# A change to a kernel

A Trainium2 kernel in raw Bass for eight cores. Each change is traced through the code before it is run; then its result is given, and at the end why.

## The inputs

From the reference program:

~~~python
D_MODEL = 1024
BATCH = 4
SEQ = 8192
DEPTH = 1
CHUNK = 64
MIX_WIDTH = D_MODEL
CONV_WIDTH = MIX_WIDTH // 2
CONV_GROUPS = 8
CONV_K = 3
GMLP_WIDTH = MIX_WIDTH - CONV_WIDTH
GMLP_HEADS = 8
GMLP_HEAD_DIM = GMLP_WIDTH // GMLP_HEADS
GMLP_BLOCK = 128
D_FF = 4 * D_MODEL
IN_PROJ = 3 * CONV_WIDTH + 2 * GMLP_WIDTH
EPS = 1e-6
kernel_name = "hybrid_conv_gmlp_parallel_block"
def setup_inputs(seed: int = 0) -> dict:
    key = jax.random.key(seed)
    ks = jax.random.split(key, 16)
    f32 = jnp.float32
    nrm = lambda k, shape, scale: (jax.random.normal(k, shape, f32) * scale)
    return {
        "x": jax.random.normal(ks[0], (BATCH, SEQ, D_MODEL), f32),
        "norm1_g": 1.0 + nrm(ks[1], (DEPTH, D_MODEL), 0.02),
        "w_in": nrm(ks[2], (DEPTH, D_MODEL, IN_PROJ), D_MODEL ** -0.5),
        "conv_w": nrm(ks[3], (DEPTH, CONV_WIDTH, CONV_K), CONV_K ** -0.5),
        "gmlp_ln_g": 1.0 + nrm(ks[4], (DEPTH, GMLP_WIDTH), 0.02),
        "gmlp_ln_b": nrm(ks[5], (DEPTH, GMLP_WIDTH), 0.02),
        "gmlp_ws": nrm(ks[6], (DEPTH, GMLP_HEADS, GMLP_BLOCK, GMLP_BLOCK), GMLP_BLOCK ** -0.5),
        "gmlp_bs": 1.0 + nrm(ks[7], (DEPTH, GMLP_HEADS, GMLP_BLOCK), 0.02),
        "out_norm_conv_g": 1.0 + nrm(ks[8], (DEPTH, CONV_WIDTH), 0.02),
        "out_norm_gmlp_g": 1.0 + nrm(ks[9], (DEPTH, GMLP_WIDTH), 0.02),
        "w_out": nrm(ks[10], (DEPTH, MIX_WIDTH, D_MODEL), MIX_WIDTH ** -0.5),
        "norm2_g": 1.0 + nrm(ks[11], (DEPTH, D_MODEL), 0.02),
        "w_up": nrm(ks[12], (DEPTH, D_MODEL, D_FF), D_MODEL ** -0.5),
        "w_down": nrm(ks[13], (DEPTH, D_FF, D_MODEL), D_FF ** -0.5),
        "final_g": 1.0 + nrm(ks[14], (D_MODEL,), 0.02),
    }
~~~

## The kernel

This version passes the check below. Parts that the changes do not touch are left out, as marked.

~~~python
import contextlib
import itertools
import numpy as np
import concourse.bass as bass
import concourse.mybir as mybir
from concourse.bass_utils import run_bass_kernel_spmd
F32 = mybir.dt.float32
BF16 = mybir.dt.bfloat16
ALU = mybir.AluOpType
AF = mybir.ActivationFunctionType
NCORES = 8
D = 1024
# ... lines 13 to 15 left out
MT = 512
# ... lines 17 to 28 left out
    def wait_ge(self, sem, value):
        if value > self.had.get(id(sem), 0):
            self.e.wait_ge(sem, value)
            self.had[id(sem)] = value
def step(work, n=1):
    for _ in itertools.islice(work, n):
        pass
def sum_counts():
    order = [("ya", 0), ("yb", 0), ("n2", 0), ("n2", 1), ("n1", 2), ("fn", 0)]
    for g in range(1, NGRP):
        a, b = 2 * g, 2 * g + 1
        order += [("n1", b), ("ya", a), ("yb", a), ("ya", b), ("yb", b), ("n2", a), ("n2", b), ("fn", a - 1)]
        if g < NGRP - 1:
            order.append(("n1", a + 2))
# ... lines 43 to 49 left out
def root_counts():
    order = []
    for g in range(NGRP):
        a, b = 2 * g, 2 * g + 1
        order += [("ya", a), ("yb", a), ("ya", b), ("yb", b)]
# ... lines 55 to 59 left out
def build_program():
# ... lines 61 to 84 left out
    with es:
# ... lines 86 to 89 left out
        X = [sb(f"X{i}", [128, 8, MT], F32) for i in range(3)]
# ... lines 91 to 114 left out
        LNS = sb("LNS", [128, 3, 4], F32)
        LNM = sb("LNM", [128, 4, 2], F32)
# ... lines 117 to 152 left out
        s_lns = sem("v_sums")
        s_lnm = sem("v_variance")
        s_lnr = sem("v_rstd")
        s_lnb = sem("v_bias")
# ... lines 157 to 165 left out
        s_yn = [sem(f"yn_done{h}") for h in range(2)]
# ... lines 167 to 171 left out
        s_dv = sem("dve_own")
# ... lines 173 to 175 left out
        def ybuf(m, which):
            if m < 2 and which == "b":
                return X[2][:, 4 * m:4 * m + 4, :]
            return YA if (m == 0 or (m > 1 and which == "a")) else YB
# ... lines 180 to 193 left out
        def yn_value(m, which, c):
            return 8 * (m // 2) + (4 if which == "b" else 0) + c + 1
        def at_value(m, p, fc):
            return 32 * (m // 2) + 8 * p + fc + 1
        def root_unused(q, i):
            for (k, m), j in ROOTS.items():
                if j == i - 2 and k == "fn":
                    q.wait_ge(s_fn, 8 * m + 8)
                elif j == i - 2 and k[0] == "y":
                    q.wait_ge(s_yn[m % 2], yn_value(m, k[1], 3))
# ... lines 204 to 207 left out
        def _(e):
# ... lines 209 to 242 left out
            def stat(key, m):
                i, _sq, ad, n = SUMS[key, m]
                ps, done = take((key, m), SB)
                q.wait_ge(s_ad, ad + n - 1)
                ones = ONESE if n == 4 else ONESD
                e.matmul(ps[:, :], lhsT=ones[:, :], rhs=SSUM[i % 2][:, :], start=True, stop=True).then_inc(done, 1)
            def stat_le(m):
                if m < 2:
                    q.wait_ge(s_ss, m + 1)
                    src = SSUM[m]
                else:
                    src = SSUM[SUMS["n1", m][0] % 2]
                ps, done = take(("le", m), SB)
                for t in range(4):
                    ins = e.matmul(ps[:, HW * t:HW * (t + 1)], lhsT=src[:, 128 * t:128 * (t + 1)],
                                   rhs=ONESD[:, 0:HW], start=True, stop=True)
                ins.then_inc(done, 1)
# ... lines 260 to 269 left out
            def v_tile(m, ts, between=None):
                g, hm = m // 2, m % 2
                for t in ts:
                    if between:
                        between(t)
                    ps, done = take(("v", m, t))
                    for k in range(8):
                        wait_ht(m, False, k)
                        if t == 0 and k == 0 and g > 0:
                            q.wait_ge(s_wvp, 16 * g)
                        ins = e.matmul(ps[:, :], lhsT=HT[:, hm, k, t * 128:(t + 1) * 128], rhs=RING[0][:, k, 512:1024],
                                       start=k == 0, stop=k == 7)
                    ins.then_inc(done, 1)
            def conv_part(m, c, which):
                g, hm = m // 2, m % 2
                slot, off, qq = {"C": (1, 512, 2 + c // 2), "X": (0, 0, c // 2), "B": (1, 0, c // 2)}[which]
                ps, done = take((which, m, c))
# ... lines 287 to 302 left out
            def conv_pair(m, cs):
                for which in "XC":
                    for c in cs:
                        conv_part(m, c, which)
# ... lines 307 to 310 left out
            def su(m, c):
                g, hm = m // 2, m % 2
                vh = vhat(m)
                ps, done = take(("S", m, c))
                q.wait_ge(s_vh, 4 * m + 4)
                q.wait_ge(s_wsr, 1)
                for t in range(4):
                    for hh in range(2):
                        h = 2 * c + hh
                        ins = e.matmul(ps[64 * hh:64 * hh + 64, t * 128:(t + 1) * 128], lhsT=vh[:, t, h * 64:(h + 1) * 64],
                                       rhs=WST[:, h, :], start=True, stop=True)
                ins.then_inc(done, 1)
                ps, done = take(("U", m, c))
                wait_w(2, g, (c // 2,))
                project(ps[:, :], done, lambda k: RING[2][:, k, c * 128:(c + 1) * 128], lambda k: HT[:, hm, k, :], range(8))
            def y_stat_pe(m, which):
                ps, done = take(("y" + which, m), SB)
                for c in range(4):
                    q.wait_ge(s_pq, 16 + (4 if which == "b" else 0) + c + 1)
                    ins = e.matmul(ps[:, :], lhsT=ONESE[:, :], rhs=VH[:, c, :], start=c == 0, stop=c == 3)
                ins.then_inc(done, 1)
            def out_part(m, dc, es_, ps, done):
                q.wait_ge(s_yn[m % 2], yn_value(m, "b" if es_[-1] > 3 else "a", 3))
                project(ps[:, :], done, lambda k: RING[3][:, k, dc * 128:(dc + 1) * 128],
                        lambda k: ATY[:, (m % 2) * 8 + k, :], es_)
            def out_proj(m, stats):
                wait_w(3, m // 2, ())
                four = [take(("out", m, dc)) for dc in range(4)]
                for dc in range(4):
                    out_part(m, dc, range(0, 4), *four[dc])
                for dc in range(8):
                    if dc in stats:
                        stats[dc]()
                    if dc < 4:
                        out_part(m, dc, range(4, 8), *four[dc])
                    else:
                        out_part(m, dc, range(8), *take(("out", m, dc)))
            def up(m, p, stats=()):
                hm = m % 2
                for fc in range(8):
                    if fc in stats:
                        stats[fc]()
                    ps, done = take(("up", m, p, fc))
                    wait_w(4 + 2 * p, m // 2, range(4))
                    for k in range(8):
                        wait_ht(m, True, k)
                        ins = e.matmul(ps[:, :], lhsT=RING[(4 + 2 * p) % 4][:, k, fc * 128:(fc + 1) * 128],
                                       rhs=HT[:, hm, k, :], start=k == 0, stop=k == 7)
                    ins.then_inc(done, 1)
# ... lines 360 to 379 left out
            ss = take(("n1", 0), SB)
# ... lines 381 to 395 left out
            for k in range(8):
# ... lines 397 to 402 left out
                if k == 2:
                    stat_le(0)
# ... lines 405 to 410 left out
            v_tile(1, (3,))
            ss = take(("n1", 1), SB)
            for c in range(8):
                first_stat(1, c, ss)
            conv_part(0, 0, "X")
            conv_part(0, 1, "X")
            conv_part(0, 0, "C")
            stat_le(1)
            conv_part(0, 1, "C")
# ... lines 420 to 430 left out
            ins.then_inc(bdone, 1)
            for c in range(4):
                su(0, c)
            conv_part(1, 2, "X")
            conv_part(1, 3, "X")
            stat("ya", 0)
            conv_part(1, 2, "C")
            conv_part(1, 3, "C")
            stat("yb", 0)
            conv_part(1, 2, "B")
            conv_part(1, 3, "B")
            for c in range(4):
                su(1, c)
            for g in range(NGRP):
                a, b = 2 * g, 2 * g + 1
                last = g == NGRP - 1
                if g > 0:
                    v_tile(a, range(4))
# ... lines 449 to 475 stand in the diff
                        elif p == 1 and g > 0:
                            up(b, 1, {2: lambda: stat("fn", a - 1)})
                        else:
                            up(b, p)
                        if p == 2 and not last:
                            down(a, p, stats={2: lambda: stat("n1", a + 2), 4: lambda: stat_le(a + 2)})
                        else:
                            down(a, p)
                        down(b, p)
                        continue
                    down(a, p, close=True)
                    up(b, p, {2: lambda: stat("fn", a)})
                    if not last:
                        down(b, p, close=True)
            b, slot = NMT - 1, (5 + 6) % 4
            for hf in range(2):
                lo = hf * HM
                def tail_part(dc, ks, ps, done):
# ... lines 494 to 500 left out
                if hf == 1:
                    tp, tdone = take(("ts", 0), SB)
# ... lines 503 to 508 left out
            tp, tdone = take(("ts", 1), SB)
# ... lines 510 to 514 left out
        def _(e):
            q = Queue(e)
            own = [0]
            def mark(ins):
                ins.then_inc(s_dv, 1)
                own[0] += 1
                return own[0]
# ... lines 522 to 528 left out
            def adds(key, m):
                i, sq, ad, n = SUMS[key, m]
                acc = SACC[i % 2]
                for c in range(1, n):
                    q.wait_ge(s_sq, sq + c + 1)
                    j = ad + c - 1
                    if c > 1:
                        q.wait_ge(s_ad, j)
                    if c < n - 1:
                        dst = acc
                    else:
                        dst = SSUM[i % 2]
                        before = [k for k, v in SUMS.items() if v[0] == i - 2]
                        for k in before:
                            b, u = U[("le", k[1]) if k[0] == "n1" else k]
                            q.wait_ge(full[b], u)
                        if i < 2:
                            b, u = U["le", i]
                            q.wait_ge(full[b], u)
                    e.tensor_tensor(out=dst[:, :], in0=acc[:, :], in1=SQF[j % 2][:, :], op=ALU.add).then_inc(s_ad, 1)
                    yield
            def y_root(m, which):
                ps, done = landed(("y" + which, m))
                r = RS[ROOTS["y" + which, m] % 2]
                root_unused(q, ROOTS["y" + which, m])
                e.scalar_tensor_tensor(out=r[:, :], in0=MS[m % 2][:, :], scalar=EPS, in1=ps[:, :], op0=ALU.mult,
                                       op1=ALU.add).then_inc(done, 1)
            def y_scale(m, which):
                src = ybuf(m, which)
                gb, eb = (GCONV, 0) if which == "a" else (GGM, 4)
                i = ROOTS["y" + which, m]
                for c in range(4):
                    q.wait_ge(s_rs, i + 1)
                    e.scalar_tensor_tensor(out=ATY[:, (m % 2) * 8 + eb + c, :], in0=src[:, c, :], scalar=pcol(gb, c),
                                           in1=RS[i % 2][:, :], op0=ALU.mult, op1=ALU.mult).then_inc(s_yn[m % 2], 1)
                    yield
            def final_scale(m):
                i = ROOTS["fn", m]
                for k in range(8):
                    q.wait_ge(s_rs, i + 1)
                    e.scalar_tensor_tensor(out=X[m % 3][:, k, :], in0=X[m % 3][:, k, :], scalar=pcol(GF, k),
                                           in1=RS[i % 2][:, :], op0=ALU.mult, op1=ALU.mult).then_inc(s_fn, 1)
                    yield
            def ln_eps(m):
                ps, done = landed(("le", m))
                v = ps[:, 0:4 * HW].rearrange("p (t j) -> p t j", t=4)
                if m > 1:
# ... lines 576 to 596 stand in the diff
            def v_bias(m, u):
                ts = slice(2 * u, 2 * u + 2)
                q.wait_ge(s_lnr, 2 * m + u + 1)
                e.scalar_tensor_tensor(out=LNB[:, ts], in0=LNM[:, ts, 0], scalar=-1.0, in1=LNR[:, ts], op0=ALU.mult,
                                       op1=ALU.mult).then_inc(s_lnb, 1)
            def v_bn(m, t):
                ps, done = landed(("v", m, t))
                if m > 0:
                    q.wait_ge(s_dv, own[0])
                w = mark(e.bn_stats(out=BNS[:, t, :], in_=ps[:, :]))
                return w
            def v_bn2(m, t, w):
                q.wait_ge(s_dv, w)
                if m > 0:
                    q.wait_ge(s_lnb, t // 2 + 1)
                mark(e.bn_aggr(out=LNM[:, t, :], in_=BNS[:, t, :]))
            zs = [0]
            z_read = []
# ... lines 615 to 623 left out
            def conv_c(m, c):
                i = take_rl()
                rl_read[i] = ("X", m, c)
                ps, done = landed(("C", m, c))
                q.wait_ge(s_r2, m + 1)
                e.tensor_tensor(out=RL[i][:, :], in0=ps[:, :], in1=R2[m % 2][:, :], op=ALU.mult).then_inc(done, 1)
                return i
            def conv_x(m, c, i):
                z = zs[0]
                zs[0] += 1
                zb = Z[z % 2]
                if z > 1:
                    q.wait_ge(s_tap, z - 1)
                    q.wait_ge(s_dv, z_read[z - 2])
                ps, done = landed(("X", m, c))
                read_before(("C", m, c))
                e.tensor_tensor(out=zb[:, 2:2 + MT], in0=ps[:, :], in1=RL[i][:, :], op=ALU.mult).then_inc(done, 1)
                return z
            def conv_join(m, c, z):
                zb = Z[z % 2]
                q.wait_ge(s_dv, tail_of[c])
                w = mark(e.tensor_copy(out=zb[:, 0:2], in_=ZT[:, c, :]))
                q.wait_ge(s_dv, w)
                read_before(("X", m, c))
                tail_of[c] = mark(e.tensor_copy(out=ZT[:, c, :], in_=zb[:, MT:MT + 2]))
                return w
            def conv_taps(m, c, z, joined):
                zb, y = Z[z % 2], ybuf(m, "a")
                w = joined
                q.wait_ge(s_tap, z + 1)
                for tap in (1, 0):
                    q.wait_ge(s_dv, w)
                    w = mark(e.scalar_tensor_tensor(out=y[:, c, :], in0=zb[:, tap:tap + MT], scalar=pcol(CW, 3 * c + tap),
                                                    in1=y[:, c, :], op0=ALU.mult, op1=ALU.add))
                z_read.append(w)
                return w
            def conv_b(m, c, w):
                y = ybuf(m, "a")
# ... lines 662 to 675 stand in the diff
                if m == 0:
                    hc = cs[0] // 2
                    ps, done = landed(("hz", hc))
                    v = ps[:, 0:4 * HW].rearrange("p (c j) -> p c j", c=2)
                    q.wait_ge(s_ch, hc + 1)
                    e.tensor_tensor(out=ZH[:, 2 * hc:2 * hc + 2, :], in0=v[:, :, HW:2 * HW], in1=CH[:, 2 * hc:2 * hc + 2, :],
                                    op=ALU.mult).then_inc(done, 1)
                    read_before(("hz", hc))
                    w = mark(e.tensor_copy(out=ZT[:, 2 * hc:2 * hc + 2, :], in_=ZH[:, 2 * hc:2 * hc + 2, HW - 2:HW]))
                    for c in cs:
                        tail_of[c] = w
                ww = [conv_join(m, c, z) for c, z in zip(cs, zz)]
                step(work, n)
                ww = [conv_taps(m, c, z, w) for c, z, w in zip(cs, zz, ww)]
                for c, w in zip(cs, ww):
                    conv_b(m, c, w)
            def su(m, c, work=(), n=0):
                i = take_rl()
                rl_read[i] = ("U", m, c)
                y = ybuf(m, "b")
                ps, done = landed(("S", m, c))
                bias = BIAS[:, c, :].unsqueeze(1).broadcast_to([128, 4, 128])
                e.scalar_tensor_tensor(out=RL[i][:, :].rearrange("p (t i) -> p t i", t=4),
                                       in0=ps[:, :].rearrange("p (t i) -> p t i", t=4), scalar=pcol(GLN, c), in1=bias,
                                       op0=ALU.mult, op1=ALU.add).then_inc(done, 1)
                step(work, n and 1)
                ps, done = landed(("U", m, c))
                read_before(("S", m, c))
                e.tensor_tensor(out=y[:, c, :], in0=ps[:, :], in1=RL[i][:, :], op=ALU.mult).then_inc(done, 1)
                step(work, n - 1 if n else 0)
            added = {}
            def add_x(key, m, dc):
                ps, done = landed(key)
                if (m, dc) in added:
                    read_before(added[m, dc])
                added[m, dc] = key
                e.tensor_tensor(out=X[m % 3][:, dc, :], in0=ps[:, :], in1=X[m % 3][:, dc, :], op=ALU.add).then_inc(done, 1)
            def out_proj(m, work, n):
                for dc in range(8):
                    add_x(("out", m, dc), m, dc)
                    step(work, n)
            ups = [0]
            def up(m, p, work=(), skip=0):
                hm = m % 2
                for fc in range(8):
                    r = ups[0]
                    ups[0] += 1
                    if r >= 4:
                        was = relu_order[r - 4]
                        q.wait_ge(s_at[was[0] % 2], at_value(*was))
                    relu_order.append((m, p, fc))
                    if r % 4 in rl_read:
                        read_before(rl_read.pop(r % 4))
                    ps, done = landed(("up", m, p, fc))
                    q.wait_ge(s_rsf, m + 1)
                    e.scalar_tensor_tensor(out=RL[r % 4][:, :], in0=ps[:, :], scalar=0.0, in1=RSF[hm][:, :], op0=ALU.max,
                                           op1=ALU.mult).then_inc(done, 1)
                    if fc >= skip:
                        step(work)
            relu_order = []
            def down(m, p, work=(), skip=0):
                for dc in range(8):
                    add_x(("dn", m, p, dc), m, dc)
# ... lines 739 to 745 left out
            def cast_wv(k):
                q.wait_ge(s_wvl[k // 2], 16)
                e.tensor_copy(out=RING[0][:, k, 512:1024], in_=X[2][:, k, :]).then_inc(s_wv, 1)
            def gain(m, k):
                q.wait_ge(s_x[m][k // 2], 16)
                e.tensor_scalar(out=HT[:, m, k, :], in0=X[m][:, k, :], scalar1=pcol(G1, k), scalar2=None,
                                op0=ALU.mult).then_inc(s_htd, 1)
# ... lines 753 to 765 left out
            w1 = v_bn(0, 1)
            v_bn2(0, 0, w0)
            gain(1, 5)
            v_bn2(0, 1, w1)
# ... lines 770 to 782 left out
            def halo(k):
                q.wait_ge(s_hr, 1)
                e.scalar_tensor_tensor(out=HH[:, k, :], in0=XH[:, k, :], scalar=pcol(G1, k), in1=RSH, op0=ALU.mult,
                                       op1=ALU.mult).then_inc(s_hh, 1)
            w1 = v_bn(1, 1)
# ... lines 788 to 791 left out
            v_bn2(1, 1, w1)
# ... lines 793 to 805 left out
            ya0 = adds("ya", 0)
            conv_pair(1, (0, 1), ya0, 1)
            q.wait_ge(s_wst[0], 16)
            w = mark(e.tensor_copy(out=WST[:, 0:4, :], in_=WSF[0]))
            q.wait_ge(s_wst[1], 16)
            w = mark(e.tensor_copy(out=WST[:, 4:8, :], in_=WSF[1]))
            q.wait_ge(s_dv, w)
# ... lines 813 to 815 left out
            for c in range(4):
                ps, done = landed(("bias",))
                ins = e.scalar_tensor_tensor(out=BIAS[:, c, :], in0=ps[:, 128 * c:128 * (c + 1)], scalar=pcol(BLN, c),
                                             in1=BIAS[:, c, :], op0=ALU.mult, op1=ALU.add)
                if c < 3:
                    w = mark(ins)
                else:
                    ins.then_inc(done, 1)
            q.wait_ge(s_dv, w)
            read_before(("bias",))
            su(0, 0)
            su(0, 1)
            su(0, 2, ya0, 1)
            su(0, 3)
            step(ya0, 2)
            yb0 = adds("yb", 0)
            step(yb0, 2)
            y_root(0, "a")
            step(yb0, 1)
            early = itertools.chain(y_scale(0, "a"))
            ii = [conv_c(1, c) for c in (2, 3)]
            zz = [conv_x(1, c, i) for c, i in zip((2, 3), ii)]
            ww = [conv_join(1, c, z) for c, z in zip((2, 3), zz)]
            step(early, 1)
            ww0 = conv_taps(1, 2, zz[0], ww[0])
            step(early, 1)
            ww1 = conv_taps(1, 3, zz[1], ww[1])
            conv_b(1, 2, ww0)
            conv_b(1, 3, ww1)
            step(early, 2)
            y_root(0, "b")
            early = itertools.chain(y_scale(0, "b"))
            for c in range(4):
                su(1, c, early, 1)
            step(early, 4)
            for g in range(NGRP):
# ... lines 852 to 895 stand in the diff
                work = y_scale(b, "a")
                add_x(("out", a, 4), a, 4)
                step(work, 2)
                add_x(("out", a, 5), a, 5)
                step(work, 2)
                y_root(b, "b")
                add_x(("out", a, 6), a, 6)
                add_x(("out", a, 7), a, 7)
                step(y_scale(b, "b"), 4)
                work = adds("n2", a)
                out_proj(b, work, 1)
                work = adds("n2", b)
                up(a, 0, work, 1)
                up(b, 0)
                down(a, 0)
                down(b, 0)
                work = adds("fn", a - 1) if g > 0 else iter(())
                up(a, 1, work, 1)
                up(b, 1)
# ... lines 915 to 917 left out
                work = adds("n1", a + 2) if not last else iter(())
                up(a, 2)
                up(b, 2, work, 1)
# ... lines 921 to 924 left out
                up(a, 3)
                work = adds("fn", a)
                down(a, 3, work, 2)
                up(b, 3, work)
# ... lines 929 to 934 left out
            for hf in range(2):
                lo, hi = hf * HM, (hf + 1) * HM
                for dc in range(8):
                    ps, done = landed(("tl", hf, dc))
                    read_before(added[b, dc])
                    e.tensor_tensor(out=X[b % 3][:, dc, lo:hi], in0=ps[:, 0:HM], in1=X[b % 3][:, dc, lo:hi],
                                    op=ALU.add).then_inc(done, 1)
                for k in range(8) if hf == 1 else ():
                    q.wait_ge(s_rs, ROOTS["t", 0] + 1)
                    read_before(("tl", 0, k))
                    e.scalar_tensor_tensor(out=X[b % 3][:, k, 0:HM], in0=X[b % 3][:, k, 0:HM], scalar=pcol(GF, k),
                                           in1=RS[ROOTS["t", 0] % 2][:, 0:HM], op0=ALU.mult, op1=ALU.mult).then_inc(s_tf, 1)
            for k in range(8):
                q.wait_ge(s_rs, ROOTS["t", 1] + 1)
                read_before(("tl", 1, k))
                e.scalar_tensor_tensor(out=X[b % 3][:, k, HM:MT], in0=X[b % 3][:, k, HM:MT], scalar=pcol(GF, k),
                                       in1=RS[ROOTS["t", 1] % 2][:, 0:HM], op0=ALU.mult, op1=ALU.mult).then_inc(s_tf, 1)
        @block.scalar
        def _(e):
            q = Queue(e)
            own = [0]
            def mark(ins):
                ins.then_inc(s_ac, 1)
                own[0] += 1
                return own[0]
# ... lines 960 to 982 left out
            def y_squares(m, which):
                return squares("y" + which, m, ybuf(m, which),
                               lambda c: read_before(("B" if which == "a" else "U", m, c)))
            def x_landed(m):
                return lambda c: q.wait_ge(s_x[m % 3][c // 2], x_value(m))
            def n1_root(m):
                hm = m % 2
                ps, done = landed(("n1", m))
                w = mark(e.activation(out=R2[hm][:, :], in_=ps[:, :], func=AF.Ln, bias=EPST[:, :], scale=1.0))
                if m < 2:
                    e.activation(out=SSUM[m][:, :], in_=ps[:, :], func=AF.Identity).then_inc(s_ss, 1)
                e.activation(out=MS[hm][:, :], in_=ps[:, :], func=AF.Identity, bias=EPST[:, :], scale=1.0).then_inc(done, 1)
                q.wait_ge(s_ac, w)
                e.activation(out=R2[hm][:, :], in_=R2[hm][:, :], func=AF.Exp, scale=-1.0).then_inc(s_r2, 1)
            def y_root(m, which):
                r = RS[ROOTS["y" + which, m] % 2]
                read_before(("y" + which, m))
                w = mark(e.activation(out=r[:, :], in_=r[:, :], func=AF.Ln))
                q.wait_ge(s_ac, w)
                e.activation(out=r[:, :], in_=r[:, :], func=AF.Exp, scale=-0.5).then_inc(s_rs, 1)
# ... lines 1003 to 1010 left out
            def n2_root(m):
                r = RSF[m % 2]
                ps, done = landed(("n2", m))
                e.activation(out=r[:, :], in_=ps[:, :], func=AF.Ln, bias=EPST[:, :], scale=1.0).then_inc(done, 1)
                read_before(("n2", m))
                e.activation(out=r[:, :], in_=r[:, :], func=AF.Exp, scale=-0.5).then_inc(s_rsf, 1)
            def gain(m, base, k):
                e.activation(out=HT[:, m % 2, k, :], in_=X[m % 3][:, k, :], func=AF.Identity,
                             scale=pcol(base, k)).then_inc(s_hta[m % 2], 1)
            def gains1(m):
                for k in range(8):
                    q.wait_ge(s_x[m % 3][k // 2], x_value(m))
                    landed(("up", m - 2, 3, 7))
# ... lines 1024 to 1031 left out
            def v_root(m, u):
                ts = slice(2 * u, 2 * u + 2)
                q.wait_ge(s_lnm, 2 * m + u + 1)
                w = mark(e.activation(out=LNR[:, ts], in_=LNM[:, ts, 1], func=AF.Ln))
                q.wait_ge(s_ac, w)
                e.activation(out=LNR[:, ts], in_=LNR[:, ts], func=AF.Exp, scale=-0.5).then_inc(s_lnr, 1)
            def v_norm(m, t):
                ps, done = landed(("v", m, t))
                q.wait_ge(s_lnb, 2 * m + t // 2 + 1)
                vn[0] += 1
                w = 4 * m + t + 1
                ins = e.activation(out=vhat(m)[:, t, :], in_=ps[:, :], func=AF.Identity, bias=LNB[:, t:t + 1],
                                   scale=LNR[:, t:t + 1])
                ins.then_inc(done, 1)
            vn = [0]
            def v_done():
                e.activation(out=LNS[:, 2, 0:1], in_=EPST[:, :], func=AF.Identity).then_inc(s_vh, 4)
            def v_sums(m, t):
                ps, done = landed(("v", m, t))
                vh = vhat(m)
                if t == 0:
                    q.wait_ge(s_lnm, 2 * m)
                w = e.activation(out=vh[:, t, :], in_=ps[:, :], func=AF.Identity, accum_out=LNS[:, 0, t:t + 1])
                w.then_inc(s_lns, 1)
                q.wait_ge(s_lns, 8 * (m - 2) + 2 * t + 1)
                w = e.activation(out=vh[:, t, :], in_=ps[:, :], func=AF.Square, accum_out=LNS[:, 1, t:t + 1])
                w.then_inc(s_lns, 1)
            def tap(m, c):
                read_before(("X", m, c))
                e.activation(out=ybuf(m, "a")[:, c, :], in_=Z[zs[0] % 2][:, 2:2 + MT], func=AF.Identity,
                             scale=pcol(CW, 3 * c + 2)).then_inc(s_tap, 1)
                zs[0] += 1
            zs = [0]
            ups = [0]
            def relu2(m, p, work=(), n=0, roots=None):
                hm = m % 2
                for fc in range(8):
                    if roots and fc in roots:
                        roots[fc]()
                    r = ups[0]
                    ups[0] += 1
                    read_before(("up", m, p, fc))
                    if p > 0:
                        landed(("dn", m, p - 1, 7))
                    else:
                        landed(("out", m, 7))
                    e.activation(out=ATY[:, hm * 8 + fc, :], in_=RL[r % 4][:, :], func=AF.Square).then_inc(s_at[hm], 1)
                    step(work, n)
            for j in range(4):
                e.dma_start(out=X[2][:, 2 * j:2 * j + 2, :], in_=wv[:, 2 * j:2 * j + 2, :]).then_inc(s_wvl[j], 16)
# ... lines 1082 to 1084 left out
            def sq_pe(m, c):
                if m == 1:
                    if c < 7:
                        q.wait_ge(s_sp, c + 1)
                    else:
                        landed(("n1", 0))
                e.activation(out=ATY[:, 2 + c, :], in_=X[m][:, c, :], func=AF.Square).then_inc(s_pq, 1)
# ... lines 1092 to 1101 left out
            n1_root(0)
# ... lines 1103 to 1117 left out
            n1_root(1)
# ... lines 1119 to 1127 left out
            tap(0, 0)
            halo_c(0)
            tap(0, 1)
            ya0 = y_squares(0, "a")
            step(ya0, 2)
            tap(1, 0)
            tap(1, 1)
            tap(0, 2)
            halo_c(1)
            tap(0, 3)
            step(ya0, 2)
            def y_sq_pe(which, c):
                read_before(("B" if which == "a" else "U", 1, c))
                if which == "a":
                    landed(("S", 0, 3))
                else:
                    landed(("ya", 1))
                e.activation(out=VH[:, c, :], in_=ybuf(1, which)[:, c, :], func=AF.Square).then_inc(s_pq, 1)
            yb0 = y_squares(0, "b")
            step(yb0, 4)
            y_root(0, "a")
            y_sq_pe("a", 0)
            y_sq_pe("a", 1)
            tap(1, 2)
            tap(1, 3)
            y_root(0, "b")
            y_sq_pe("a", 2)
            y_sq_pe("a", 3)
            for g in range(NGRP):
                a, b = 2 * g, 2 * g + 1
                last = g == NGRP - 1
                if g > 0:
                    for t in range(4):
                        v_sums(a, t)
                    v_root(a, 0)
                    v_norm(a, 0)
                    v_norm(a, 1)
                    v_root(a, 1)
                    v_norm(a, 2)
                    v_norm(a, 3)
                    v_done()
                    w1 = gains1(b)
                    w2 = squares("n1", b, X[b % 3], x_landed(b))
                    for c in range(4):
                        tap(a, c)
# ... lines 1173 to 1183 stand in the diff
                    v_norm(b, 0)
                    v_norm(b, 1)
                    v_root(b, 1)
                    v_norm(b, 2)
# ... lines 1188 to 1196 stand in the diff
                    step(w1, 1)
                    y_root(b, "a")
                    step(w1, 3)
                    y_root(b, "b")
                else:
                    w1 = gains2(a)
                    step(w1, 1)
                    y_root(b, "a")
                    for c in range(4):
                        y_sq_pe("b", c)
                    step(w1, 3)
                    y_root(b, "b")
                w2 = squares("n2", a, X[a % 3], lambda c: read_before(("out", a, c)))
                step(w2, 2)
# ... lines 1211 to 1219 stand in the diff
                relu2(b, 0)
                w2 = iter(())
                if g > 0:
                    w2 = squares("fn", a - 1, X[(a - 1) % 3], lambda c: read_before(("dn", a - 1, 3, c)))
                relu2(a, 1, w2, 2)
                relu2(b, 1, roots={4: lambda: fn_root(a - 1)} if g > 0 else None)
                relu2(a, 2)
                w2 = iter(())
                if not last:
                    w2 = squares("n1", a + 2, X[(a + 2) % 3], x_landed(a + 2))
                relu2(b, 2, w2, 2)
                if not last:
                    n1_root(a + 2)
                relu2(a, 3)
                if not last:
                    step(gains1(a + 2), 8)
                w2 = squares("fn", a, X[a % 3], lambda c: read_before(("dn", a, 3, c)))
                step(w2, 8)
                relu2(b, 3, roots={4: lambda: fn_root(a)})
            b = NMT - 1
            for hf in range(2):
                lo, hi = hf * HM, (hf + 1) * HM
                for dc in range(8):
                    read_before(("tl", hf, dc))
                    if hf == 1:
                        if dc < 7:
                            q.wait_ge(s_sp, 7 + 7 + dc + 1)
                        else:
                            landed(("ts", 0))
                    e.activation(out=VS[:, dc, :], in_=X[b % 3][:, dc, lo:hi], func=AF.Square).then_inc(s_ts, 1)
                i = ROOTS["t", hf]
                root_unused(q, i)
                ps, done = landed(("ts", hf))
                e.activation(out=RS[i % 2][:, 0:HM], in_=ps[:, 0:HM], func=AF.Ln, bias=EPST[:, :], scale=1.0).then_inc(done, 1)
                read_before(("ts", hf))
                e.activation(out=RS[i % 2][:, 0:HM], in_=RS[i % 2][:, 0:HM], func=AF.Exp, scale=-0.5).then_inc(s_rs, 1)
        @block.gpsimd
        def _(e):
# ... lines 1258 to 1261 left out
            def slot_free(i, g):
# ... lines 1263 to 1265 left out
                if i < 3:
                    consumed(("up" if i % 2 == 0 else "dn", b - 2, 2 + i // 2, 7))
                elif i == 3:
                    consumed(("dn", b - 2, 3, 7))
                elif i == 4:
                    consumed(("X", b, 3))
# ... lines 1272 to 1277 left out
                else:
                    consumed(("up" if i % 2 == 0 else "dn", b, (i - 8) // 2, 7))
# ... lines 1280 to 1294 left out
            for g in range(NGRP):
# ... lines 1296 to 1299 left out
                else:
# ... lines 1301 to 1303 left out
                    q.wait_ge(s_yn[1], yn_value(b, "b", 3))
# ... lines 1305 to 1310 left out
                consumed(("up", a, 0, 7))
                whole(6, g)
                consumed(("up", b, 0, 7))
# ... lines 1314 to 1322 left out
        def _(e):
            q = Queue(e)
            def load_x(m):
                xb = m % 3
                for j in range(4):
# ... lines 1328 to 1330 left out
                    e.dma_start(out=X[xb][:, 2 * j:2 * j + 2, :], in_=src).then_inc(s_x[xb][j], 16)
            def store_x(m):
                dst = oT[m].rearrange("p (k t) -> p k t", k=8)
                for j in range(4):
                    q.wait_ge(s_fn, 8 * m + 2 * j + 2)
                    e.dma_start(out=dst[:, 2 * j:2 * j + 2, :], in_=X[m % 3][:, 2 * j:2 * j + 2, :]).then_inc(s_st[m % 3][j], 16)
            src = xT[0].rearrange("p (k t) -> p k t", k=8)
            for j in range(4):
                e.dma_start(out=X[0][:, 2 * j:2 * j + 2, :], in_=src[:, 2 * j:2 * j + 2, :]).then_inc(s_x[0][j], 16)
# ... lines 1340 to 1347 left out
            for g in range(NGRP):
# ... lines 1349 to 1352 left out
                if not last:
                    if g == 0:
                        q.wait_ge(s_yn[1], yn_value(1, "b", 3))
                    bk, n = U["up", a, 1, 0]
# ... lines 1357 to 1363 left out
            for hf in range(2):
                for j in range(4):
                    q.wait_ge(s_tf, 8 * hf + 2 * j + 2)
                    e.dma_start(out=dst[:, 2 * j:2 * j + 2, hf * HM:(hf + 1) * HM],
                                in_=X[b % 3][:, 2 * j:2 * j + 2, hf * HM:(hf + 1) * HM]).then_inc(s_tst[hf], 16)
# ... lines 1369 to 1429 left out
~~~

## The check

Each version is built for the chip and then run in the instruction-level simulator with its race detector on. The run must end, and the outputs must be finite and agree with the reference within bounds. A version can fail by a data race, a semaphore race, a deadlock, NaN or inf, wrong values, a read of memory that it has not written, or a refusal by the build. The simulator fills memory that was never written with NaN and refuses most reads of bytes that still belong to an earlier tile.

## Change 1, to the kernel above

~~~diff
--- before.py
+++ after.py
@@ -449,27 +449,24 @@
                     for c in range(4):
                         for which in "CXB":
                             conv_part(a, c, which)
-                    su(a, 0)
-                    su(a, 1)
-                    stat("n1", b)
-                    su(a, 2)
-                    stat_le(b)
-                    su(a, 3)
-                    v_tile(b, range(4), lambda t: stat("ya", a) if t == 1 else None)
+                    for c in range(4):
+                        su(a, c)
+                    v_tile(b, range(4), lambda t: stat("n1", b) if t == 0 else stat_le(b) if t == 2 else None)
+                    stat("ya", a)
                     for c in range(4):
                         for which in "CXB":
                             conv_part(b, c, which)
-                            if c == 0 and which == "X":
-                                stat("yb", a)
+                        if c == 0:
+                            stat("yb", a)
                     for c in range(4):
                         su(b, c)
                 if g == 0:
                     out_proj(a, {1: lambda: y_stat_pe(b, "a"), 5: lambda: y_stat_pe(b, "b")})
                 else:
                     out_proj(a, {1: lambda: stat("ya", b), 5: lambda: stat("yb", b)})
-                out_proj(b, {7: lambda: stat("n2", a)})
+                out_proj(b, {})
                 for p in range(4):
-                    up(a, p)
+                    up(a, p, {1: lambda: stat("n2", a)} if p == 0 else {})
                     if p < 3:
                         if p == 0:
                             up(b, 0, {2: lambda: stat("n2", b)})
@@ -576,21 +573,20 @@
                     q.wait_ge(s_lnm, 2 * (m - 2) + 2)
                 e.tensor_scalar(out=LNE[:, m % 2, :], in0=v[:, :, 0], scalar1=8.0 * EPS if m < 2 else EPS,
                                 scalar2=EPS * EPS, op0=ALU.mult, op1=ALU.add).then_inc(done, 1)
+            def v_variance_sums(m, u):
+                ts = slice(2 * u, 2 * u + 2)
+                q.wait_ge(s_lns, 8 * (m - 2) + 4 * u + 4)
+                q.wait_ge(s_lnb, 2 * m - 2 + u + 1)
+                w = mark(e.tensor_scalar(out=LNM[:, ts, 0], in0=LNS[:, 0, ts], scalar1=1.0 / 512.0, scalar2=None,
+                                         op0=ALU.mult))
+                q.wait_ge(s_dv, w)
+                w = mark(e.tensor_tensor(out=LNS[:, 2, ts], in0=LNM[:, ts, 0], in1=LNM[:, ts, 0], op=ALU.mult))
+                q.wait_ge(s_dv, w)
+                mark(e.scalar_tensor_tensor(out=LNM[:, ts, 1], in0=LNS[:, 1, ts], scalar=1.0 / 512.0,
+                                            in1=LNS[:, 2, ts], op0=ALU.mult, op1=ALU.subtract))
             def v_variance(m, u):
                 ts = slice(2 * u, 2 * u + 2)
-                if m < 2:
-                    q.wait_ge(s_dv, own[0])
-                else:
-                    q.wait_ge(s_lns, 8 * (m - 2) + 4 * u + 4)
-                    q.wait_ge(s_lnb, 2 * m - 2 + u + 1)
-                    w = mark(e.tensor_scalar(out=LNM[:, ts, 0], in0=LNS[:, 0, ts], scalar1=1.0 / 512.0, scalar2=None,
-                                             op0=ALU.mult))
-                    q.wait_ge(s_dv, w)
-                    w = mark(e.tensor_tensor(out=LNS[:, 2, ts], in0=LNM[:, ts, 0], in1=LNM[:, ts, 0], op=ALU.mult))
-                    q.wait_ge(s_dv, w)
-                    w = mark(e.scalar_tensor_tensor(out=LNM[:, ts, 1], in0=LNS[:, 1, ts], scalar=1.0 / 512.0,
-                                                    in1=LNS[:, 2, ts], op0=ALU.mult, op1=ALU.subtract))
-                    q.wait_ge(s_dv, w)
+                q.wait_ge(s_dv, own[0])
                 read_before(("le", m))
                 e.tensor_tensor(out=LNM[:, ts, 1], in0=LNM[:, ts, 1], in1=LNE[:, m % 2, ts],
                                 op=ALU.add).then_inc(s_lnm, 1)
@@ -662,14 +658,17 @@
                 ps, done = landed(("B", m, c))
                 q.wait_ge(s_dv, w)
                 e.tensor_tensor(out=y[:, c, :], in0=ps[:, :], in1=y[:, c, :], op=ALU.mult).then_inc(done, 1)
-            def conv(m, c, work=(), n=0):
-                i = conv_c(m, c)
-                step(work, n and 1)
-                z = conv_x(m, c, i)
-                w = conv_join(m, c, z)
-                step(work, n - 1 if n else 0)
-                w = conv_taps(m, c, z, w)
-                conv_b(m, c, w)
+            def conv(m, behind):
+                z = w = 0
+                for c in range(4):
+                    i = conv_c(m, c)
+                    z1 = conv_x(m, c, i)
+                    w1 = conv_join(m, c, z1)
+                    if c > 0:
+                        conv_b(m, c - 1, conv_taps(m, c - 1, z, w))
+                    z, w = z1, w1
+                    behind(c)
+                conv_b(m, 3, conv_taps(m, 3, z, w))
             def conv_pair(m, cs, work=(), n=0):
                 ii = [conv_c(m, c) for c in cs]
                 zz = [conv_x(m, c, i) for c, i in zip(cs, ii)]
@@ -852,44 +851,49 @@
                 a, b = 2 * g, 2 * g + 1
                 last = g == NGRP - 1
                 if g > 0:
+                    v_variance_sums(a, 0)
                     v_variance(a, 0)
                     v_bias(a, 0)
+                    v_variance_sums(a, 1)
                     v_variance(a, 1)
                     v_bias(a, 1)
-                    work = adds("n1", b)
-                    conv(a, 0)
-                    for c in range(1, 4):
-                        conv(a, c, work, 2)
-                    step(work, 8)
-                    work = adds("ya", a)
+                    n1b = adds("n1", b)
+                    conv(a, lambda c: step(n1b, 1 if c > 0 else 0))
                     for c in range(4):
-                        su(a, c, work, 1)
-                    step(work, 3)
+                        su(a, c, n1b, 1)
+                    step(n1b, 8)
+                    step(adds("ya", a), 3)
+                    v_variance_sums(b, 0)
                     ln_eps(b)
-                    step(adds("yb", a), 3)
-                    y_root(a, "a")
                     v_variance(b, 0)
-                    work = itertools.chain(y_scale(a, "a"))
+                    work = adds("yb", a)
+                    step(work, 2)
                     v_bias(b, 0)
                     step(work, 2)
+                    v_variance_sums(b, 1)
                     v_variance(b, 1)
-                    step(work, 2)
                     v_bias(b, 1)
-                    conv(b, 0)
-                    y_root(a, "b")
-                    work = itertools.chain(y_scale(a, "b"))
-                    for c in range(1, 4):
-                        conv(b, c, work, 2)
-                    step(work, 4)
-                    work = adds("ya", b)
+                    scale_a, scale_b = y_scale(a, "a"), y_scale(a, "b")
+                    def behind(c):
+                        if c == 0:
+                            y_root(a, "a")
+                        if c == 1:
+                            step(scale_a, 2)
+                            y_root(a, "b")
+                        if c == 2:
+                            step(scale_a, 2)
+                        if c == 3:
+                            step(scale_b, 2)
+                    conv(b, behind)
+                    step(scale_b, 2)
                     for c in range(4):
-                        su(b, c, work, 1)
-                    step(work, 3)
+                        su(b, c)
+                    step(adds("ya", b), 3)
                 work = adds("yb", b) if g > 0 else iter(())
                 add_x(("out", a, 0), a, 0)
+                step(work, 1)
+                add_x(("out", a, 1), a, 1)
                 step(work, 2)
-                add_x(("out", a, 1), a, 1)
-                step(work, 1)
                 add_x(("out", a, 2), a, 2)
                 y_root(b, "a")
                 add_x(("out", a, 3), a, 3)
@@ -1173,11 +1177,10 @@
                         step(w1, 2)
                         step(w2, 2)
                     step(y_squares(a, "a"), 4)
-                    n1_root(b)
                     step(y_squares(a, "b"), 4)
                     v_sums(b, 0)
+                    n1_root(b)
                     v_sums(b, 1)
-                    y_root(a, "a")
                     v_root(b, 0)
                     v_sums(b, 2)
                     v_sums(b, 3)
@@ -1188,9 +1191,11 @@
                     v_norm(b, 3)
                     v_done()
                     tap(b, 0)
+                    y_root(a, "a")
+                    tap(b, 1)
                     y_root(a, "b")
-                    for c in range(1, 4):
-                        tap(b, c)
+                    tap(b, 2)
+                    tap(b, 3)
                     step(y_squares(b, "a"), 4)
                     step(y_squares(b, "b"), 4)
                     w1 = gains2(a)
@@ -1211,9 +1216,9 @@
                 step(w1, 4)
                 step(w2, 6)
                 w1 = gains2(b)
-                step(w1, 6)
+                step(w1, 7)
                 n2_root(a)
-                step(w1, 2)
+                step(w1, 1)
                 w2 = squares("n2", b, X[b % 3], lambda c: read_before(("out", b, c)))
                 relu2(a, 0, w2, 2)
                 n2_root(b)
~~~

### Trace

1. The hunks in order.
 - PE, g > 0: `su(a, c)` runs without stats. `stat("n1", b)` and `stat_le(b)` move into `v_tile(b)` at t = 0 and t = 2, `stat("ya", a)` after that tile, `stat("yb", a)` after part B of c = 0.
 - PE: `stat("n2", a)` moves from `out_proj(b)` into `up(a, 0)` at fc = 1.
 - DVE: `v_variance` splits; the sums part (LNS, LNM, s_lns, s_lnb, s_dv) becomes `v_variance_sums`.
 - DVE: `conv` becomes a four-channel pipeline with one channel of lag (Z, RL, ZT, s_tap, z_read).
 - DVE group body: the adds for n1, ya and yb, the LayerNorm steps, y_root and y_scale are reordered; two steps between the "out" adds swap.
 - ACT: `n1_root(b)` moves between `v_sums(b, 0)` and `v_sums(b, 1)`; the `y_root(a, ...)` calls move among `tap(b, ...)`; the gains2(b) split goes from 6/2 to 7/1.

2. The LayerNorm split for a, with g = 1 and m = 2. `v_variance_sums(2, 0)` waits `s_lns` >= 4 and `s_lnb` >= 3. ACT issues all four `v_sums(a, t)` first (8 increments), and tiles 0 and 1 gave s_lnb two each, so 4. Both waits are met. The last write of LNM[:, ts, 1] is now only `mark(...)`, with its wait dropped, but `v_variance` opens with `q.wait_ge(s_dv, own[0])`, which covers it. The m < 2 path used that same wait. The split itself is sound.

3. The pipelined `conv`: does `z_read[z - 2]` exist when it is read? At c = 2, z - 2 is channel 0, and `conv_taps(m, 0, ...)` ran inside trip c = 1 and appended. At c = 3 it is channel 1, appended in trip 2. At c = 0 and 1 the entries come from the previous tile, whose channel 3 is flushed by the last line of `conv`. All exist. Z[z % 2] of channel c is rewritten at c + 2, after `s_tap` >= z - 1 and the s_dv wait. Two tiles suffice.

4. Can `conv(a, ...)` on DVE and the tap/squares loop on ACT block one another? The adds read `SQF[j % 2]`, so two SQF tiles alternate. Square c = 0 goes to `acc` (the first add has `in0=acc`), and square c ≥ 1 is paired with add j = ad + c - 1. Square c therefore overwrites the tile that add j - 2 reads.
 ACT: tap 0, squares 0 and 1; tap 1, squares 2 and 3; tap 2, squares 4 and 5; tap 3, squares 6 and 7. Square 3 needs add 1, square 5 needs add 3, square 7 needs add 5.
 DVE: trip 1 needs tap 0 and then does add 1; trip 2 needs tap 1 and does add 2; trip 3 needs tap 2 and does add 3; the flush needs tap 3. Square 5 waits only for add 3, which needs square 3 and tap 2, both earlier on ACT. Adds 4 to 7 follow in `su(a, c, n1b, 1)`. No cycle here.

5. The same ring further on, through ya and yb of tile a. Take n1(b)'s adds as j = 0..6. By sum_counts, ya(a) has j = 7, 8, 9 and yb(a) has j = 10, 11, 12, since each four-channel sum has n - 1 = 3 adds.
 ACT issues `step(y_squares(a, "a"), 4)`, then `step(y_squares(a, "b"), 4)`, then `v_sums(b, 0)`, `n1_root(b)`, `v_sums(b, 1)`.
 ya's square 3 (j = 9) needs j = 7, which is in `step(adds("ya", a), 3)` on DVE; reached after `su(a, 3)` and `step(n1b, 8)`. That closes.
 yb's square 1 (j = 10) needs j = 8, and square 2 (j = 11) needs j = 9; both are ya adds and done. yb's square 3 (j = 12) writes SQF[0], the tile that j = 10 reads, and j = 10 is yb's own first add.

6. Where does DVE perform j = 10? The new order is
 `step(adds("ya", a), 3)`
 `v_variance_sums(b, 0)`
 `ln_eps(b)`
 `v_variance(b, 0)`
 `work = adds("yb", a)`
 `step(work, 2)`.
 So j = 10 is issued only after `v_variance_sums(b, 0)`. With m = 3, u = 0, that waits `q.wait_ge(s_lns, 8 * (m - 2) + 4 * u + 4)`, i.e. s_lns >= 12. Tile 2 gave 8, and the other four come from `v_sums(b, 0)` and `v_sums(b, 1)`, two each. ACT issues these only after yb's fourth square.

7. Is the cycle complete? ACT: yb square 3 waits for add j = 10, and behind it stand v_sums(b, 0) and v_sums(b, 1). DVE: stands at s_lns >= 12, with add j = 10 behind it. The Trainium skill's page on PSUM states that ScalarE and VectorE queues are strict FIFO, so neither engine reaches past its blocked instruction. In the old order `step(adds("yb", a), 3)` stood before `v_variance(b, 0)`, so add j = 10 ran when square 1 was done and the ring moved on; the move removed that.
 The body of `squares` (within lines 960 to 982) is left out, so its wait is not printed. The two-tile indexing is printed. Without a wait on s_ad, square 3 could overwrite SQF[0] before add j = 10 read it, and the race detector would have flagged this in the passing version. The wait is therefore implied by the printed accesses.

8. Could another engine break the cycle? s_ad is incremented only in `adds` on DVE, and s_lns only in `v_sums` on ACT. PE can finish `v_tile(b)` and then stands at `stat("yb", a)` at the latest, since that needs all three yb adds. No.

9. The remaining places, briefly. `stat("n2", a)` at fc = 1 of up(a, 0): DVE's `up(a, 0)` needs s_rsf from n2_root(a), which needs that stat; PE issues it after one up group, which needs nothing from that root. gains2(b) at 7/1 issues one gain sooner. The two "out" steps still total three yb adds. In conv(b), `behind(0)` issues y_root(a, "a") before the first conv_taps of b, and ACT's `tap(b, 0)` comes before its y_root, so that order fits. All of conv(b) is met after the cycle.

10. Weighing. Steps 5 to 7 give a cycle met at g = 1, the first group with this code, on every schedule: ACT at the fourth square of yb(2), DVE at s_lns >= 12. A data race would need `squares` to lack the wait that its two-tile ring requires, which is far less likely. No wrong operand or unwritten read was found earlier. The forecast is that the run stops with ACT and DVE waiting on each other.

Verdict before the run: it deadlocks (chance of passing: 3 in 100).

### Result

The version deadlocked.

~~~text
DeadlockException: Deadlock detected!
simulate(): machine quiescent with 5 timeline(s) still parked — deadlock:
  Core 0: DVE waits for ACT, ACT waits for DVE.
  Core 0: DVE is stuck at I-8757 (EventSemaphore, just before kernel.py:580): v_sums (Sem188) is 8 and must be >= 12. ACT I-11733 (Activation, kernel.py:1058) would add 1, but comes 3 instructions after I-11730, where ACT is stuck; 39 more instructions would add to it.
  Core 0: ACT is stuck at I-11730 (EventSemaphore, just before kernel.py:985): square_adds (Sem185) is 44 and must be >= 45. DVE I-8771 (TensorTensor, kernel.py:545) would add 1, but comes 14 instructions after I-8757, where DVE is stuck; 144 more instructions would add to it.
  Core 0: PL is stuck at I-13077 (EventSemaphore, just before kernel.py:1286): ps_full6 (Sem106) is 31 and must be >= 33. PE I-2492 (Matmult, kernel.py:240) would add 1, but comes 64 instructions after I-2428, where PE is stuck; 78 more instructions would add to it.
  Core 0: SP is stuck at I-13199 (EventSemaphore, just before kernel.py:1341): final_scaled (Sem205) is 8 and must be >= 10. DVE I-9174 (TensorScalarPtr, kernel.py:566) would add 1, but comes 417 instructions after I-8757, where DVE is stuck; 47 more instructions would add to it.
  Core 0: PE is stuck at I-2428 (EventSemaphore, just before kernel.py:257): ps_free7 (Sem115) is 17 and must be >= 18. ACT I-11738 (Activation, kernel.py:998) would add 1, but comes 8 instructions after I-11730, where ACT is stuck; 35 more instructions would add to it.
~~~

## Trying a fix

Steps 5 to 7 found it. ACT's `square_adds` 44, needing 45, is yb's fourth square waiting for its sum's first add; DVE's `v_sums` 8, needing 12, is `v_variance_sums(b, 0)`, issued before that add. The repair issues two yb adds before it.

~~~diff
--- before.py
+++ after.py
@@ -864,9 +864,9 @@
                     step(n1b, 8)
                     step(adds("ya", a), 3)
+                    work = adds("yb", a)
+                    step(work, 2)
                     v_variance_sums(b, 0)
                     ln_eps(b)
                     v_variance(b, 0)
-                    work = adds("yb", a)
-                    step(work, 2)
                     v_bias(b, 0)
                     step(work, 2)
@@ -875,12 +875,9 @@
                     v_bias(b, 1)
                     scale_a, scale_b = y_scale(a, "a"), y_scale(a, "b")
+                    y_root(a, "a")
+                    step(scale_a, 4)
                     def behind(c):
-                        if c == 0:
-                            y_root(a, "a")
                         if c == 1:
-                            step(scale_a, 2)
                             y_root(a, "b")
-                        if c == 2:
-                            step(scale_a, 2)
                         if c == 3:
                             step(scale_b, 2)
@@ -1191,6 +1188,6 @@
                     v_norm(b, 3)
                     v_done()
+                    y_root(a, "a")
                     tap(b, 0)
-                    y_root(a, "a")
                     tap(b, 1)
                     y_root(a, "b")
~~~

Two yb adds need only squares 0 to 2, so ACT reaches `v_sums`. A hidden fault is mended too: `ybuf` gives both tiles YA, and `tap(b, 0)` overwrote it before `y_scale(a, "a")` read it. The root and four scales now precede `conv(b, behind)` and the taps; `stat("ya", a)` needs only `ln_eps(b)`, already issued. The remaining risk is an order resting on left-out waits; a pass is likely. Chance of passing: 84 in 100.

The patched version passed the check.

The run confirms that the reported deadlock is gone; the patched version was not run on a chip. The patch cures the fault and keeps the change's split and pipeline. It gives up the `y_root(a, "a")` and `scale_a` steps inside `conv(b, behind)`. No run tested those hunks alone, so the YA overwrite is read from code. "needs only `ln_eps(b)`" is false: `stat("ya", a)` also waits `s_ad` for ya's adds.

## Why change 1 failed

A deadlock needs no particular timing here: each of two waits has its only remaining increments behind the other, in queues that the PSUM page gives as strict FIFO, so a chip would hang too (not run).

Before change 1, `step(adds("yb", a), 3)` before `v_variance(b, 0)` kept the ring moving. `n1_root(b)` before yb's squares kept `ln_eps(b)` from waiting behind them.

The trace in hindsight. The forecast was right, by steps 5 to 7; j = 10 there is absolute add 44. The body of `squares` is left out, and step 7 inferred its `s_ad` wait from the printed accesses; the message confirms it.

Step 3, "whose channel 3 is flushed by the last line of `conv`": for tile 2 the previous tile used `ww1 = conv_taps(1, 3, zz[1], ww[1])`.

Step 8, "PE can finish `v_tile(b)`": PE stops inside it, at `stat_le(b)`, needing the done increment in `n1_root(b)`. The trace missed that this makes a second cycle: `ln_eps(b)` also stood before the yb adds and needs that `stat_le(b)`, while `n1_root(b)` stands behind the fourth yb square. The patched version issues two yb adds before `ln_eps(b)` as well, which opens both cycles.

Step 9, "so that order fits": `ybuf` gives tiles 2 and 3 the same YA for "a", and `tap(b, 0)` waits only for part X. `conv` runs `conv_taps`, which waits for that tap, on channel 0 before `behind(1)`, so channel 0 would be overwritten before `scale_a` reads it (no run reached this). Step 10, "A data race would need `squares` to lack the wait", overlooks this hazard. The patched version issues all four `scale_a` steps before `conv(b, behind)`.

To carry over. When reordering two FIFO engines that share a two-tile ring, check for each moved wait that its increments do not stand behind a ring write that needs an add now placed after that wait. When a scale moves past a tap, check also whether both tiles' buffers are the same one.
